# A change to a kernel

A Trainium2 kernel in raw Bass. Each change is traced through the code before it is run; then its result is given, and at the end why.

## The inputs

From the reference program:

~~~python
D_MODEL = 1024
BATCH = 1
SEQ = 256
DEPTH = 1
DEC_BATCH = 8
DEC_SEQ = 4
PAST_LEN = 2048
PAGE_SIZE = 128
D_MIX = D_MODEL
D_RET = D_MIX // 2
D_MOBA = D_MIX - D_RET
RET_HEADS = 4
RET_DK = D_RET // RET_HEADS
RET_DV = D_RET // RET_HEADS
RET_CHUNK = 128
MOBA_HEADS = 8
MOBA_HD = D_MOBA // MOBA_HEADS
MOBA_BLOCK = 256
MOBA_TOPK = 3
MOBA_Q_BLOCK = 64
N_EXPERTS = 32
TOP_K = 4
D_FF = D_MODEL
SWIGLU_LIMIT = 7.0
SWIGLU_ALPHA = 1.702
ROPE_BASE = 10000.0
EPS = 1e-5
D_IN = 4 * D_RET + 3 * D_MOBA
SPLIT_POINTS = (D_RET, 2 * D_RET, 3 * D_RET, 4 * D_RET, 4 * D_RET + D_MOBA, 4 * D_RET + 2 * D_MOBA)
NEG = -1e30
kernel_name = 'hymba_retention_moba_moe_step'
_drawn_inputs = setup_inputs
def setup_inputs(seed: int = 0) -> dict:
    key = jax.random.key(seed)
    ks = jax.random.split(key, 18)
    f32 = jnp.float32
    n_pages = PAST_LEN // PAGE_SIZE
    n_used = DEC_BATCH * n_pages
    n_phys = n_used + n_used // 4
    def nrm(k, shape, s):
        return jax.random.normal(k, shape, f32) * s
    return {
        'x_prompt': nrm(ks[0], (BATCH, SEQ, D_MODEL), 1.0),
        'x_sample': nrm(ks[1], (DEC_BATCH, DEC_SEQ, D_MODEL), 1.0),
        'cache_k': nrm(ks[2], (DEPTH, n_phys, PAGE_SIZE, MOBA_HEADS, MOBA_HD), 1.0),
        'cache_v': nrm(ks[3], (DEPTH, n_phys, PAGE_SIZE, MOBA_HEADS, MOBA_HD), 1.0),
        'state_ret': nrm(ks[4], (DEPTH, DEC_BATCH, RET_HEADS, RET_DK, RET_DV), 0.3),
        'page_table': jax.random.permutation(ks[5], n_phys)[:n_used].reshape(DEC_BATCH, n_pages).astype(jnp.int32),
        'norm1_g': 1.0 + nrm(ks[6], (DEPTH, D_MODEL), 0.02),
        'w_in': nrm(ks[7], (DEPTH, D_MODEL, D_IN), D_MODEL ** -0.5),
        'ret_norm_g': 1.0 + nrm(ks[8], (DEPTH, D_RET), 0.02),
        'w_out': nrm(ks[9], (DEPTH, D_MIX, D_MODEL), D_MIX ** -0.5),
        'norm2_g': 1.0 + nrm(ks[10], (DEPTH, D_MODEL), 0.02),
        'router_w': nrm(ks[11], (DEPTH, D_MODEL, N_EXPERTS), D_MODEL ** -0.5),
        'router_b': nrm(ks[12], (DEPTH, N_EXPERTS), 0.01),
        'w_gate_up': nrm(ks[13], (DEPTH, N_EXPERTS, D_MODEL, 2 * D_FF), D_MODEL ** -0.5),
        'b_gate_up': nrm(ks[14], (DEPTH, N_EXPERTS, 2 * D_FF), 0.01),
        'w_down': nrm(ks[15], (DEPTH, N_EXPERTS, D_FF, D_MODEL), D_FF ** -0.5),
        'b_down': nrm(ks[16], (DEPTH, N_EXPERTS, D_MODEL), 0.01),
        'final_norm_g': 1.0 + nrm(ks[17], (D_MODEL,), 0.02),
    }
def setup_inputs(seed=0):
    import zlib
    import numpy as np
    out = dict(_drawn_inputs(seed))
    spreads = {}
    factors = {'b_gate_up': 8.0, 'b_down': 8.0, 'final_norm_g': 2.853}
    for name, (base, spread) in spreads.items():
        noise = np.random.default_rng([zlib.crc32(name.encode()), seed]).standard_normal(out[name].shape)
        drawn = base * np.exp(spread * noise) if base else spread * noise
        out[name] = __import__('jax').numpy.asarray(drawn.astype(out[name].dtype))
    for name, factor in factors.items():
        out[name] = (out[name] * factor).astype(out[name].dtype)
    return out
~~~

## The kernel

This version passes the check below. Parts that the changes do not touch are left out, as marked.

~~~python
from contextlib import ExitStack
import numpy as np
import concourse.bass as bass
from concourse import mybir
F32 = mybir.dt.float32
I32 = mybir.dt.int32
U32 = mybir.dt.uint32
ALU = mybir.AluOpType
ACT = mybir.ActivationFunctionType
AXX = mybir.AxisListType.X
P = 128
D = 1024
KC = D // P
# ... lines 14 to 18 left out
TOK = LP + NS
# ... lines 20 to 57 left out
    half = 64
# ... lines 59 to 106 left out
class Ring:
# ... lines 108 to 114 left out
    def filled(self, instruction):
        instruction.then_inc(self.full, 1)
        self.n += 1
        return self.n
# ... lines 119 to 129 left out
def build_kernel(nc, t, table, outs):
    with ExitStack() as ctx:
# ... lines 132 to 136 left out
        arena = ctx.enter_context(nc.sbuf_tensor("arena", [P, WORDS], F32))
        psum = ctx.enter_context(nc.psum_tensor("psum", [P, 8, 512], F32))
# ... lines 139 to 149 left out
        x_sb = at(DN + 4096, TILES, D)
# ... lines 151 to 166 left out
        gain = at(cur, 28); cur += 28
# ... lines 168 to 199 left out
        MX = cur; cur += 2304
        mix_t = at(MX, KC, TOK)
        gain2_in = at(SR + 256, 256)
        q_own = at(MX + D, 2, 4, NS)
        k_rows = at(MX + D + 256, 2 * PAGES).bitcast(U32)
        v_pages = at(MX + D + 288, 2 * SEQS, 8)
        v_first = at(MX + D + 416, 2 * SEQS)
# ... lines 207 to 221 left out
        down_slot = [at(a, 4, D) for a in SLOT_AT]
# ... lines 223 to 232 left out
        y = at(SR, TILES, D)
        f_gain = at(SR + 3072, D)
        h2_t = at(HT, KC, TOK)
        hn = at(Z, TILES, D)
        out2 = at(Z + 3072, D)
# ... lines 238 to 254 left out
        squares = at(HT, D)
# ... lines 256 to 275 left out
        before = at(RW + 154, 2, 64)
# ... lines 277 to 306 left out
        win_in = [sem(f"win_in{i}") for i in range(3)]
# ... lines 308 to 313 left out
        state_in, y_in, y_s_in, fg_in, bias_in = map(sem, ("state_in", "y_in", "y_s_in", "fg_in", "bias_in"))
        a_full, a_empty, d_full, d_empty = map(sem, ("a_full", "a_empty", "d_full", "d_empty"))
# ... lines 316 to 322 left out
        o_evac = [sem(f"o_evac{i}") for i in range(2)]
# ... lines 324 to 329 left out
        wo_full, y_zero, y_ready, y_std, y_rstd, hn_ready = map(sem, (
            "wo_full", "y_zero", "y_ready", "y_std", "y_rstd", "hn_ready"))
# ... lines 332 to 351 left out
        mark = {}
# ... lines 353 to 364 left out
        def _(pe):
            A = Ring((0, 1), a_full, a_empty)
            V = Ring((2, 3), d_full, d_empty)
            mm, tr = nc.tensor.matmul, nc.tensor.transpose
            def transposes(ring, blocks, rows=P):
# ... lines 370 to 376 left out
                return ring.filled(last)
            def evacuated(marks):
                for ring, n in marks:
                    pe.wait_ge(ring.empty, n)
# ... lines 381 to 394 left out
            V.filled(last)
# ... lines 396 to 403 left out
            pe.wait_ge(a_empty, n_x)
            pe.wait_ge(d_empty, V.n)
            def sample_part(b):
                if b == 0:
                    pe.wait_ge(win_in[0], 16)
# ... lines 409 to 415 left out
                return A.filled(last)
# ... lines 417 to 431 left out
            def prompt_part(b, tile, amid=None):
                units = UNITS_IN[2 * b + tile]
                first = sum(UNITS_IN[0:2 * b + tile])
                if tile == 0 and b:
                    pe.wait_ge(win_in[b % 3], 16 * (b // 3 + 1))
# ... lines 437 to 439 left out
                for k in range(KC):
                    last = mm(psum[:, bank, :], h_t[:, k, tile * P:(tile + 1) * P],
                              w[:, k, :], start=k == 0, stop=k == KC - 1)
                    if k == KC - 1:
                        n = A.filled(last)
# ... lines 445 to 448 left out
                    if k == 3 and amid is not None:
                        value_set(amid)
# ... lines 451 to 456 left out
            mark["q_sample"] = (a_full, sample_part(0), q_bank)
            prompt_part(0, 0)
            mq = prompt_part(0, 1)
            mark["block0"] = (a_full, A.n)
# ... lines 461 to 463 left out
            mark["block1"] = (a_full, A.n)
            mark["z1"] = [(a_empty, mk)]
            pe.wait_ge(a_empty, mq)
            slot_transposes(0)
            prompt_part(2, 0)
            pe.wait_ge(a_empty, mk)
# ... lines 470 to 472 left out
            pe.wait_ge(a_empty, mkt[2])
# ... lines 474 to 479 left out
            mark["block2"] = (a_full, A.n)
            mark["z2"] = [(a_empty, mv)]
# ... lines 482 to 484 left out
            mark["block3"] = (a_full, A.n)
            mark["z3"] = [(a_empty, n_rq)]
# ... lines 487 to 489 left out
            mark["block4"] = (a_full, A.n)
            mark["z4"] = [(a_empty, n_rk)]
# ... lines 492 to 498 left out
            def own_transposes(g):
# ... lines 500 to 506 left out
                own_done[g] = V.filled(last)
            def value_set(n):
                seq, half = n // 2, n % 2
                g, s = seq // 4, seq % 4
                bank = 6 + seq % 2
                if half == 0:
                    if seq == 0:
                        pe.wait_ge(s_evac, 8)
                    elif seq >= 2:
                        pe.wait_ge(o_evac[seq % 2], seq // 2)
                if s == 0:
                    pe.wait_ge(a_empty, pt_done[g, half])
                pe.wait_ge(v_in[n % 3], 16 * (n // 3 + 1))
                pt = pt_sb(g, half)
                for r in range(8):
                    j = r % 4
                    last = mm(psum[NS * j:NS * (j + 1), bank, :], pt[:, r, s::4], v_raw(n)[:, r, :],
                              start=half == 0 and r < 4, stop=half == 1 and r >= 4, skip_group_check=True)
                last.then_inc(v_used, 1)
            def sum_groups(g):
                pe.wait_ge(o_evac[0], 2 * g + 2)
                pe.wait_ge(o_evac[1], 2 * g + 2)
                pe.wait_ge(mvs_ready, 1)
                pe.wait_ge(d_empty, own_done[g])
                V.wait_empty(pe)
                for s in range(4):
                    mm(psum[NS * s:NS * (s + 1), V.bank(), :], pt_own[0:NS, g, s::4], mv_s[0:NS, :],
                       start=True, stop=False, skip_group_check=True)
                for s in range(4):
                    last = mm(psum[NS * s:NS * (s + 1), V.bank(), :], const("expert"), o_raw(g)[:, s, :],
                              start=False, stop=True, skip_group_check=True)
                summed[g] = V.filled(last)
                mark[f"sum{g}"] = (d_full, summed[g])
                mark[f"o_norm{g}"] = (d_empty, summed[g])
# ... lines 541 to 547 left out
            mark["block5"] = (a_full, A.n)
            mark["z5"] = [(a_empty, n_rv)]
# ... lines 550 to 552 left out
            for u in range(6):
# ... lines 554 to 561 left out
                V.filled(last)
# ... lines 563 to 565 left out
                elif u == 3:
                    value_set(0)
            value_set(1)
            prompt_part(6, 0, 2)
            value_set(3)
            prompt_part(6, 1, 4)
            n_rg = sample_part(6)
            mark["block6"] = (a_full, A.n)
            mark["z6"] = [(a_empty, n_rg)]
            value_set(5)
# ... lines 576 to 579 left out
            value_set(6)
            pe.wait_ge(a_empty, A.n)
            pe.wait_ge(d_empty, V.n)
            for half, ring in ((0, A), (1, V)):
# ... lines 584 to 596 left out
                ring.filled(last)
            mark["prompt_o"] = [(A.full, A.n), (V.full, V.n)]
            value_set(7)
# ... lines 600 to 602 left out
            sum_groups(0)
# ... lines 604 to 611 left out
            o_transposes(0)
            value_set(8)
            pe.wait_ge(qdec_ready, 1)
            rt.append((A, transposes(A, [q_dec[:, 0, c, :] for c in range(4)])))
            rt.append((V, transposes(V, [q_dec[0:NS, 1, c, :] for c in range(4)], NS)))
            mark["ret_t"] = [(A.full, A.n), (V.full, V.n)]
            value_set(9)
            evacuated(rt[-2:])
            sc = []
            for tile in range(3):
                w = COLS[tile]
                lo = tile * P
                V.wait_empty(pe)
                for h in range(RH):
                    last = mm(psum[0:w, V.bank(), h * w:(h + 1) * w], rk_t[:, h, lo:lo + w],
                              rq_t[:, h, lo:lo + w], start=True, stop=True)
                sc.append(V.filled(last))
            mark["sc"] = (d_full, sc[2])
            pe.wait_ge(kdec_ready, 1)
            for tile, ring in ((0, A), (1, V)):
                ring.wait_empty(pe)
                for h in range(RH):
                    last = mm(psum[:, ring.bank(), h * P:(h + 1) * P], k_dec[:, tile, h, :],
                              z_rv[:, tile, h * P:(h + 1) * P], start=True, stop=True)
                n = ring.filled(last)
                if tile == 0:
                    n_st1 = n
                    mark["st1"] = (a_empty, n)
            value_set(10)
            def output_part(tile, half, bank, chunks):
                for k in chunks:
                    last = mm(psum[:, bank, :], mix_t[:, k, tile * P:(tile + 1) * P],
                              win[:, (7 + half) % 3, k, :], start=k == 4, stop=k == 3,
                              skip_group_check=True)
                return last
            def output_sample(half):
                A.wait_empty(pe)
                for k in range(KC):
                    for j in range(4):
                        last = mm(psum[NS * j:NS * (j + 1), A.bank(), 0:P], mix_t[:, k, LP:TOK],
                                  win[:, (7 + half) % 3, k, j * P:(j + 1) * P],
                                  start=k == 0, stop=k == KC - 1)
                mark[f"w_out_s{half}"] = (a_empty, A.filled(last))
            def retention_output(tile):
                A.wait_empty(pe)
                for h in range(RH):
                    o = psum[:, A.bank(), h * P:(h + 1) * P]
                    last = mm(o, sc_p[:, tile, h, :], z_rv[:, tile, h * P:(h + 1) * P],
                              start=True, stop=tile == 0, skip_group_check=True)
                    if tile == 1:
                        last = mm(o, qd_t[:, h, :], st1[:, h, :], start=False, stop=True,
                                  skip_group_check=True)
                mark[f"ret_out{tile}"] = (a_empty, A.filled(last))
            def sample_retention_output():
                A.wait_empty(pe)
                o = [psum[NS * h:NS * (h + 1), A.bank(), 0:P] for h in range(RH)]
                for h in range(RH):
                    mm(o[h], sc_s[0:NS, h, :], z_rv[0:NS, 2, h * P:(h + 1) * P],
                       start=True, stop=False, skip_group_check=True)
                for s in range(SEQS):
                    for h in range(RH):
                        last = mm(o[h], qdm_flat[:, h, NS * s:NS * (s + 1)], state[:, s, h, :],
                                  start=False, stop=s == SEQS - 1, skip_group_check=True)
                A.filled(last)
            pe.wait_ge(d_empty, sc[2])
            pe.wait_ge(state_in, 16)
            sample_retention_output()
            pe.wait_ge(a_empty, n_st1)
            retention_output(0)
            retention_output(1)
            value_set(11)
            def sample_state(h):
                pe.wait_ge(vblk_ready, h + 1)
                for half in range(2):
                    V.wait_empty(pe)
                    last = mm(psum[:, V.bank(), :], k_dec[0:NS, 2, h, :],
                              v_blk[0:NS, 4 * half:4 * half + 4, :], start=True, stop=True)
                    V.filled(last)
                mark[f"vblk{h}"] = (V.full, V.n)
            attention, retention = range(4, 8), range(4)
            pe.wait_ge(win_in[1], 16 * 3)
            sample_state(0)
            output_part(0, 0, 4, attention)
            value_set(12)
            sample_state(1)
            pe.wait_ge(own_ready, 1)
            output_part(1, 0, 5, attention)
# ... lines 699 to 717 stand in the diff
                    j = k % 4
                    last = mm(psum[E * j:E * (j + 1), 4 + tile, P:P + w], rw[:, k, :],
                              h2_t[:, k, H2[tile]:H2[tile] + w], start=k < 4, stop=k >= 4, skip_group_check=True)
                return last
            def logits_sum(tile):
                w = COLS[tile]
                mm(psum[0:w, LOGITS[tile], E * tile:E * (tile + 1)], lg_t[:, H2[tile]:H2[tile] + w], const("expert"),
                   start=True, stop=True).then_inc(lg_full, 1)
            def turn_y(ring, tile, k0):
                transposes(ring, [y[:, tile, k * P:(k + 1) * P] for k in range(k0, k0 + 4)])
# ... lines 728 to 736 stand in the diff
            output_sample(1)
            pe.wait_ge(y_ready, 1)
# ... lines 739 to 748 stand in the diff
            logits(0, range(KC)).then_inc(lg_part, 1)
            output_part(1, 1, 7, range(6, 8))
            pe.wait_ge(lg_copied, 1)
            logits_sum(0)
            logits_sum(2)
            pe.wait_ge(y_ready, 3)
            turn_y(A, 1, 0)
            output_part(1, 1, 7, range(0, 3))
            pe.wait_ge(a_empty, A.n)
            logits(1, range(4))
            output_part(1, 1, 7, range(3, 4)).then_inc(wo_full, 1)
            mark["w_out"] = (wo_full, 4)
            stay_busy(384)
            pe.wait_ge(y_ready, 4)
            turn_y(V, 1, 4)
            stay_busy(256)
            pe.wait_ge(d_empty, V.n)
            logits(1, range(4, KC)).then_inc(lg_part, 1)
            stay_busy(128)
            pe.wait_ge(lg_copied, 2)
            logits_sum(1)
            pe.wait_ge(late_in, 32)
            def count(tile, lhs, src, **flags):
                return mm(psum[:, 6, E * tile:E * (tile + 1)], lhs, picked[:, src, :],
                          skip_group_check=True, **flags)
            pe.wait_ge(picked_ready, 2)
            count(0, earlier, 0, start=True, stop=True)
            count(1, ones, 0, start=False, stop=False)
            count(2, ones, 0, start=False, stop=False)
            count(2, earlier, 2, start=False, stop=False)
            stay_busy(512)
            stay_busy(128)
            pe.wait_ge(picked_ready, 3)
            count(1, earlier, 1, start=False, stop=True)
            count(2, ones, 1, start=False, stop=True).then_inc(rank_full, 1)
            for tile in range(TILES):
                last = mm(psum[:, 0, 0:E], ones, picked[:, tile, :], start=tile == 0, stop=tile == TILES - 1)
            last.then_inc(rank_full, 1)
            stay_busy(256)
            def gather(n, kk, first=False):
                pe.wait_ge(sel_ready, n + 1)
                home, at_col = (FIRST_XT, 0) if first and kk else ((6, 7), 2 * P * kk)
                for m in range(2):
                    for bank in range(2):
                        cols = slice(512 * bank + 256 * kk + m, 512 * bank + 256 * (kk + 1), 2)
# ... lines 794 to 797 left out
                    for bank in range(2):
                        cols = slice(512 * bank + 256 * kk + m, 512 * bank + 256 * (kk + 1), 2)
                        o = psum[:, home[bank], at_col + P * m:at_col + P * (m + 1)]
                        rows = slice(NS * bank, NS * (bank + 1))
# ... lines 802 to 858 left out
            def pair(n, landed, ahead):
# ... lines 860 to 862 left out
                for e in range(2):
                    lhs = slice(SLOTS * e, SLOTS * (e + 1))
# ... lines 865 to 909 left out
            def last_pair(n, landed):
                pe.wait_ge(xt_ready, n + 1)
                pe.wait_ge(esel_ready, n + 1)
                def gates(e):
                    lhs = slice(SLOTS * e, SLOTS * (e + 1))
# ... lines 915 to 1005 left out
        def _(act):
            A = Ring((0, 1), a_full, a_empty)
# ... lines 1008 to 1022 left out
            def evacuate_scaled(dst, w, tile, chunks, gains):
                A.wait_full(act)
                for n, k in enumerate(chunks):
                    ins = copy(dst[:, k, tile * P:tile * P + w],
                               psum[:, A.bank(), n * w:(n + 1) * w], scale=gains[:, k:k + 1])
                A.emptied(ins)
# ... lines 1029 to 1035 left out
            def square(tile):
                r = COLS[tile]
                act.wait_ge(x_in[tile], 16)
                link(nc.scalar.activation(at(MX, D)[0:r], x_sb[0:r, tile, :], ACT.Square,
                                          accum_out=stat[0:r, tile:tile + 1]))
            def square_root(tiles):
                nc.scalar.activation(stat[:, 3 + tiles.start:3 + tiles.stop], stat[:, tiles], ACT.Sqrt,
                                     scale=1.0 / D, bias=const("eps")).then_inc(x_rms, 1)
            square(2)
            square_root(slice(2, 3))
# ... lines 1046 to 1048 left out
            evacuate_scaled(h_t, P, 0, range(4), gain)
            evacuate_scaled(h_t, P, 1, range(4), gain)
            evacuate_scaled(h_t, NS, 2, range(KC), gain)
            square(0)
            square(1)
            square_root(slice(0, 2))
# ... lines 1055 to 1063 left out
            def probabilities(g):
                act.wait_ge(soft_bias, g + 1)
                for b in range(8):
                    s = s_raw[:, g, 256 * b:256 * (b + 1)]
                    ins = nc.scalar.activation(s, s, ACT.Exp, bias=sm[:, g, 24 + b:25 + b],
                                               scale=SCALE, accum_out=sm[:, g, 40 + b:41 + b])
                ins.then_inc(probs_ready, 1)
                nc.scalar.activation(own_s[:, g, :], own_s[:, g, :], ACT.Exp,
                                     bias=sm[:, g, 32:33], scale=SCALE,
                                     accum_out=sm[:, g, 48:49]).then_inc(own_probs, 1)
# ... lines 1074 to 1080 left out
            def evacuate_sequence(seq):
                act.wait_ge(v_used, 2 * seq + 2)
                copy(o_raw(seq // 4)[:, seq % 4, :], psum[:, 6 + seq % 2, :]).then_inc(o_evac[seq % 2], 1)
# ... lines 1084 to 1096 left out
            act.wait_ge(a_empty, A.n)
# ... lines 1098 to 1105 left out
            evacuate_t(mk_t, 0)
            evacuate_t(mk_t, 1)
            evacuate_t(mk_t, 2)
            evacuate_block(z[:, 2], 1)
            evacuate_scores(3)
            evacuate_sample(z[0:NS, 2, 2, :])
            act.wait_ge(a_empty, A.n)
            copy(mv_s[0:NS, :], z[0:NS, 2, 2, :]).then_inc(mvs_ready, 1)
            evacuate_block(z[:, 0])
            evacuate_scores(4)
            evacuate_block(z[:, 0], 1)
            evacuate_scores(5)
            evacuate_sample(z[0:NS, 0, 2, :])
            act.wait_ge(mk_stored, 32)
            evacuate_block(z[:, 1])
            evacuate_scores(6)
            evacuate_block(z[:, 1], 1)
            evacuate_scores(7)
            evacuate_sample(z[0:NS, 1, 2, :])
            evacuate_block(z_rv)
            probabilities(0)
            evacuate_block(z_rv, 1)
            evacuate_sample(z_rv[0:NS, 2, :])
            for part in range(4):
                evacuate_pt(0, part)
            act.wait_ge(p_bias, 1)
            for b in range(MH):
                ins = nc.scalar.activation(s_prompt[:, b, :], s_prompt[:, b, :], ACT.Exp,
                                           bias=pm[:, 16 + b:17 + b], scale=SCALE,
                                           accum_out=pm[:, 32 + b:33 + b])
            for h in range(MH):
                s = s_prompt[:, 8 + 2 * h:10 + 2 * h, :]
                ins = nc.scalar.activation(s, s, ACT.Exp, bias=pm[:, 24 + h:25 + h], scale=SCALE,
                                           accum_out=pm[:, 40 + h:41 + h])
            ins.then_inc(p_exp, 1)
            evacuate_sequence(0)
            evacuate_block(z_rg)
            evacuate_block(z_rg, 1)
            evacuate_sample(z_rg[0:NS, 2, :])
# ... lines 1145 to 1153 stand in the diff
            evacuate_t(rq_t, 2)
            evacuate_t(rk_t, 0)
            evacuate_pt(1, 2)
            evacuate_pt(1, 3)
            evacuate(qd_t.rearrange("p h t -> p (h t)"))
            evacuate_sequence(4)
            evacuate(st1.rearrange("p h t -> p (h t)"))
            act.wait_ge(qdec_ready, 1)
            act.wait_ge(kdec_ready, 1)
            wait_all(act, mark["z6"])
            wait_all(act, mark["ret_t"])
            nc.scalar.activation(sig_g, z_rg.rearrange("p t (h d) -> p t h d", h=RH),
                                 ACT.Sigmoid).then_inc(sig_ready, 1)
            nc.scalar.activation(stat[:, 63:64], const("eps"), ACT.Sqrt)
            def evacuate_summed(tile):
                A.wait_full(act)
                for h in range(RH):
                    ins = nc.scalar.activation(ret_o[:, tile, h, :], psum[:, A.bank(), h * P:(h + 1) * P],
                                               ACT.Identity, accum_out=pm[:, 4 * tile + h:4 * tile + h + 1])
                A.emptied(ins)
            def squares_of(tile):
                r = COLS[tile]
                for h in range(RH):
                    c = 4 * tile + h
                    ins = nc.scalar.activation(squares_ret[0:r, tile, h, :], ret_o[0:r, tile, h, :],
                                               ACT.Square, bias=pm[0:r, 12 + c:13 + c],
                                               accum_out=stat[0:r, 24 + c:25 + c])
                return ins
            evacuate_sample(ret_o[0:NS, 2].rearrange("p h d -> p (h d)"))
            evacuate_summed(0)
            act.wait_ge(mean_ready, 1)
            squares_of(0)
            evacuate_summed(1)
            squares_of(2)
            act.wait_ge(mean_ready, 2)
            link(squares_of(1))
            nc.scalar.activation(stat[:, 36:48], stat[:, 24:36], ACT.Sqrt, scale=1.0 / P,
                                 bias=const("eps")).then_inc(std_ready, 1)
            evacuate_sequence(6)
            evacuate_scaled(mix_t, P, 0, range(4), gain[:, 16:20])
            evacuate_scaled(mix_t, NS, 2, range(4), gain[:, 16:20])
            def root(n, tile):
# ... lines 1196 to 1198 left out
                nc.scalar.activation(stat[:, 12 + tile:13 + tile], stat[:, 9 + tile:10 + tile], ACT.Sqrt,
                                     scale=1.0 / D, bias=const("eps")).then_inc(y_std, 1)
# ... lines 1201 to 1225 left out
            link(nc.scalar.activation(stat[:, 19:20], stat[:, 18:19], ACT.Identity, scale=1.0 / D,
                                      bias=const("eps")))
            act.wait_ge(y_ready, 4)
            link(nc.scalar.activation(hn[:, 1, 512:D], y[:, 1, 512:D], ACT.Square, accum_out=stat[:, 10:11]))
            nc.scalar.activation(stat[:, 13:14], stat[:, 10:11], ACT.Sqrt, scale=1.0 / D,
# ... lines 1231 to 1234 left out
            def gathered(n, chunks=range(KC)):
                act.wait_ge(xt_full, n + 1)
                for k in chunks:
                    ins = copy(xt[:, k, :], psum[:, 6 + k // 4, P * (k % 4):P * (k % 4 + 1)],
                               scale=gain[:, 20 + 4 * (k % 2) + k // 2:21 + 4 * (k % 2) + k // 2])
# ... lines 1240 to 1256 left out
            def last_pair(n):
# ... lines 1258 to 1265 left out
                nc.scalar.activation(stat[:, 63:64], stat[:, 9:10], ACT.Sqrt, scale=1.0 / D, bias=const("eps"))
# ... lines 1267 to 1271 left out
            def gathered_first():
                act.wait_ge(xt_first, 1)
                for k in range(4):
# ... lines 1275 to 1277 left out
                    ins = copy(xt[:, k, :], psum[:, (6, FIRST_XT[0])[k // 2], P * (k % 2):P * (k % 2 + 1)],
                               scale=gain[:, 20 + 4 * (k % 2) + k // 2:21 + 4 * (k % 2) + k // 2])
# ... lines 1280 to 1291 left out
            def root_last(tile, total):
                nc.scalar.activation(stat[:, 53 + tile:54 + tile], total, ACT.Sqrt,
                                     scale=1.0 / D, bias=const("eps")).then_inc(sq_ready, 1)
# ... lines 1295 to 1305 left out
        def _(dve):
# ... lines 1307 to 1321 left out
            def evacuate_scaled(dst, w, tile, chunks, gains):
                V.wait_full(dve)
                for n, k in enumerate(chunks):
                    ins = v.tensor_scalar(dst[:, k, tile * P:tile * P + w],
                                          psum[:, V.bank(), n * w:(n + 1) * w],
                                          gains[:, k:k + 1], None, ALU.mult)
                V.emptied(ins)
# ... lines 1329 to 1333 left out
            evacuate(gain, width=28)
            dve.wait_ge(pages_in, 16)
            for s in range(4):
                part = slice(32 * s, 32 * (s + 1))
                ins = v.tensor_scalar(k_rows[part].rearrange("p (g n) -> p g n", g=2),
                                      page_all[part].rearrange("p (g s n) -> p s g n", g=2, s=4)[:, s],
                                      32.0, const("lane")[part, 0:1], ALU.mult, ALU.add)
# ... lines 1341 to 1344 left out
            evacuate_scaled(h_t, P, 0, range(4, 8), gain)
            evacuate_scaled(h_t, P, 1, range(4, 8), gain)
# ... lines 1347 to 1366 left out
            v.tensor_scalar(v_rows, v_first, const("lane")[:, 1:2], None, ALU.add).then_inc(v_rows_ready, 1)
# ... lines 1368 to 1375 left out
            def choose(g):
# ... lines 1377 to 1388 left out
                link(v.tensor_tensor(gt, gt, eq, ALU.add))
                link(v.reduce_sum(w[:, 16:24], gt, axis=AXX))
                link(v.tensor_scalar(bias, w[:, 16:24], 2.5, NEG, ALU.is_gt, ALU.mult))
                link(v.tensor_tensor(peak, peak, bias, ALU.add))
# ... lines 1393 to 1396 left out
                v.tensor_scalar(bias, bias, w[:, 32:33], None, ALU.add).then_inc(soft_bias, 1)
            def evacuate_sequence(seq):
                dve.wait_ge(v_used, 2 * seq + 2)
                v.tensor_copy(o_raw(seq // 4)[:, seq % 4, :], psum[:, 6 + seq % 2, :]).then_inc(o_evac[seq % 2], 1)
            def normalise(g):
                V.wait_full(dve)
                V.emptied(v.tensor_scalar(o_sb[g], psum[:, V.bank(), :], sm[:, g, 51:52], None, ALU.mult))
            def heads_to_mix(g):
                V.wait_full(dve)
                ps = psum[:, V.bank(), :].rearrange("p (c s h i) -> p c s h i", c=4, s=4, h=MH)
                for c in range(4):
                    for u in range(2):
                        dst = mix_t[64 * u:64 * (u + 1), 4 + c, LP + 16 * g:LP + 16 * (g + 1)]
# ... lines 1410 to 1425 left out
            v.tensor_tensor(own_s.rearrange("p g t -> p (g t)"), psum[:, 5, 0:2 * NS],
                            const("own_mask"), ALU.add).then_inc(own_ready, 1)
# ... lines 1428 to 1432 left out
            def rotate(w, waits):
# ... lines 1434 to 1441 left out
                link(v.tensor_tensor(x2, x2, turn_1, ALU.add))
# ... lines 1443 to 1447 left out
            for u in range(6):
                V.wait_full(dve)
                if u < 2:
                    ins = v.tensor_tensor(s_prompt[:, 4 * u:4 * u + 4, :],
                                          psum[:, V.bank(), :].rearrange("p (b t) -> p b t", b=4),
                                          causal.unsqueeze(1).broadcast_to([P, 4, P]), ALU.add)
                else:
# ... lines 1455 to 1458 left out
                    ins = v.tensor_tensor(dst[:, :, 1, :], src[:, :, 1, :],
                                          causal.unsqueeze(1).broadcast_to([P, 2, P]), ALU.add)
# ... lines 1461 to 1482 left out
            V.emptied(v.tensor_copy(mix_t[:, 6:8, 0:LP],
# ... lines 1484 to 1487 left out
            normalise(0)
# ... lines 1489 to 1509 left out
                                      const("decay_s")[0:NS], ALU.mult))
            V.wait_full(dve)
            dve.wait_ge(*mark["st1"])
            for h in range(RH):
                ins = v.scalar_tensor_tensor(st2[:, h, :], st1[:, h, :], GAMMA[h] ** P,
                                             psum[:, V.bank(), h * P:(h + 1) * P], ALU.mult, ALU.add)
            dve.wait_ge(d_empty, V.emptied(ins))
            dve.sem_inc(st2_ready, 1)
            def new_states(h):
                for half in range(2):
                    V.wait_full(dve)
                    s = state[:, 4 * half:4 * half + 4, h, :]
                    V.emptied(v.scalar_tensor_tensor(
                        s, s, GAMMA[h] ** 4, psum[:, V.bank(), :].rearrange("p (s d) -> p s d", s=4),
                        ALU.mult, ALU.add))
            tm = tmp.rearrange("p t h d -> p (t h) d")
            zg = z_rg.rearrange("p t (h d) -> p (t h) d", h=RH)
            sg = sig_g.rearrange("p t h d -> p (t h) d")
            dve.wait_ge(sig_ready, 1)
            link(v.tensor_tensor(sg, sg, zg, ALU.mult))
            red = pm[:, 0:12]
            sums, means = (pm[:, a:a + 12].rearrange("p (t h) -> p t h", t=TILES) for a in (0, 12))
            def gated(tiles, wide):
                v.tensor_scalar(means[:, tiles], sums[:, tiles], -1.0 / P, None, ALU.mult).then_inc(mean_ready, 1)
                dve.wait_ge(mean_ready, 1 if wide == 2 else 2)
                link(v.tensor_tensor(tmp[:, tiles], ret_o[:, tiles],
                                     means[:, tiles].unsqueeze(3).broadcast_to([P, wide, RH, P]), ALU.add))
                link(v.tensor_tensor(tmp[:, tiles], tmp[:, tiles], sig_g[:, tiles], ALU.mult))
            dve.wait_ge(*mark["ret_out0"])
            link(v.reduce_sum(pm[0:NS, 8:12], ret_o[0:NS, 2], axis=AXX))
            gated(slice(0, TILES, 2), 2)
            dve.wait_ge(*mark["ret_out1"])
            gated(slice(1, 2), 1)
            dve.wait_ge(std_ready, 1)
            link(v.reciprocal(red, stat[:, 36:48]))
            v.tensor_tensor(tm, tm, red.unsqueeze(2).broadcast_to([P, 12, P]), ALU.mult)\
                .then_inc(ret_ready, 1)
            evacuate_sequence(5)
            dve.wait_ge(state_in, 16)
# ... lines 1549 to 1563 stand in the diff
            def turned(tile):
# ... lines 1565 to 1572 stand in the diff
            dve.wait_ge(st2_stored, 16)
            turned(0)
            dve.wait_ge(y_s_in, 16)
            dve.wait_ge(*mark["w_out_s0"])
            v.tensor_tensor(y[0:NS, 2, lo], out_s0[0:NS, :], y[0:NS, 2, lo], ALU.add)
            dve.wait_ge(*mark["w_out_s1"])
            v.tensor_tensor(y[0:NS, 2, hi], out_s1[0:NS, :], y[0:NS, 2, hi], ALU.add).then_inc(y_ready, 1)
            dve.wait_ge(wo_full, 3)
            v.tensor_tensor(y[:, 1, lo], psum[:, 5, :], y[:, 1, lo], ALU.add).then_inc(y_ready, 1)
            inverse(1, 2)
            def one_hot(n, slots, first, gated):
                dst = selg if gated else sel
                wide = [P, TILES, 2, SLOTS]
                r = rankm[:, :, bass.ds(first, 2)].unsqueeze(3).broadcast_to(wide)
                i = slots.unsqueeze(1).unsqueeze(1).broadcast_to(wide)
                if not gated:
                    v.tensor_tensor(dst, i, r, ALU.is_equal).then_inc(sel_ready, 1)
                    return
                v.tensor_tensor(dst, i, r, ALU.is_equal).then_inc(selg_eq, 1)
                dve.wait_ge(selg_eq, n + 1)
                w = gates[:, :, bass.ds(first, 2)].unsqueeze(3).broadcast_to(wide)
                v.tensor_tensor(dst, dst, w, ALU.mult).then_inc(selg_ready, 1)
            dve.wait_ge(moe_zero, 1)
            dve.wait_ge(router_in, 32)
            dve.wait_ge(late_in, 32)
            for n, tile in enumerate((0, 2, 1)):
                w = COLS[tile]
                if n == 2:
                    dve.wait_ge(wo_full, 4)
                    v.tensor_tensor(y[:, 1, hi], psum[:, 7, :], y[:, 1, hi], ALU.add).then_inc(y_ready, 1)
                    turned(1)
                    inverse(2, 1)
                    dve.wait_ge(lg_part, 2)
                    v.tensor_copy(lg_t[:, H2[1]:H2[1] + P], psum[:, 5, P:2 * P]).then_inc(lg_copied, 1)
                dve.wait_ge(lg_full, n + 1)
                dve.wait_ge(y_rstd, n + 1)
                link(v.scalar_tensor_tensor(lg[0:w, tile, :], psum[0:w, LOGITS[tile], E * tile:E * (tile + 1)],
                                            stat[0:w, 15 + tile:16 + tile], rb[0:w, :], ALU.mult, ALU.add))
                link(v.max(top_v[:, tile, :], lg[:, tile, :]))
# ... lines 1612 to 1624 left out
            link(v.tensor_scalar(picked_off, picked, -BIG, BIG, ALU.mult, ALU.add))
            dve.wait_ge(moe_zero, 2)
            dve.wait_ge(rank_full, 1)
            v.tensor_tensor(rankm[:, :, 0:E], psum[:, 6, 0:3 * E].rearrange("p (t e) -> p t e", t=3),
                            picked_off, ALU.add).then_inc(rank_ready, 1)
# ... lines 1630 to 1659 left out
            def pair(n, ahead, gates_of_both_first=False):
                for e in range(2):
# ... lines 1662 to 1671 left out
                    v.scalar_tensor_tensor(l_sb, l_sb, 1.0, g_sb, ALU.add, ALU.mult)\
# ... lines 1673 to 1680 left out
            def added(n):
                for i in range(5):
# ... lines 1683 to 1688 left out
                    v.tensor_tensor(dst, got, dst, ALU.add).then_inc(comb_added, 1)
# ... lines 1690 to 1695 left out
            for k in range(4, KC):
                if k == 6:
                    dve.wait_ge(xt_full, 1)
                ins = v.tensor_scalar(xt[:, k, :], psum[:, (7, FIRST_XT[1])[k // 2 - 2], P * (k % 2):P * (k % 2 + 1)],
                                      gain[:, 20 + 4 * (k % 2) + k // 2:21 + 4 * (k % 2) + k // 2], None, ALU.mult)
# ... lines 1701 to 1728 left out
            with dve.If(more > 0):
# ... lines 1730 to 1733 left out
                for d in (1, 2, 4, 8, 16, 32):
                    link(v.tensor_copy(a, b))
                    link(v.tensor_tensor(a[:, d:64], b[:, d:64], b[:, 0:64 - d], ALU.add))
# ... lines 1737 to 1774 left out
            final_norm(2, 1, y_out[:, 1, lo], psum[:, TAIL_BANKS[1][0], :], f_gain[:, lo])
            v.scalar_tensor_tensor(y_out[:, 1, hi], psum[:, TAIL_BANKS[1][1], :], stat[:, 54:55], f_gain[:, hi],
                                   ALU.mult, ALU.mult).then_inc(yo_ready, 1)
        @block.gpsimd
        def _(pool):
# ... lines 1780 to 1842 left out
            g_.tensor_tensor(rw, rw, gain[:, 8:16].unsqueeze(2).broadcast_to([P, KC, E]), ALU.mult)\
                .then_inc(rw_ready, 1)
            wait_all(pool, mark["ret_mix"])
# ... lines 1846 to 1854 left out
        def _(sp):
# ... lines 1856 to 1865 left out
            def load_block(b):
# ... lines 1867 to 1870 left out
                sp.dma_start(win[:, b % 3], src).then_inc(win_in[b % 3], 16)
# ... lines 1872 to 1893 left out
            def load_part(e, part, slot):
                if part < 4:
                    src = w_gu[e] if isinstance(e, int) else w_gu[bass.ds(e, 1)].rearrange("a d f -> (a d) f")
                    src, dst = src[256 * part:256 * (part + 1), :], gate_slot[slot]
                else:
                    src = w_dn[e] if isinstance(e, int) else w_dn[bass.ds(e, 1)].rearrange("a d f -> (a d) f")
                    src, dst = src[512 * (part - 4):512 * (part - 3), :], down_slot[slot]
                sp.dma_start(dst, src.rearrange("(p m) n -> p m n", p=P)).then_inc(wt_in[slot], 16)
            def load_turn(t):
                load_part(t // PARTS, t % PARTS, t % RING)
            sp.wait_ge(kdec_ready, 1)
            sp.dma_start(rw, t["router_w"][0].rearrange("(k p) e -> p k e", p=P)).then_inc(router_in, 16)
            sp.dma_start(rb, t["router_b"][0:1].partition_broadcast(P).rearrange("p a e -> p (a e)"))\
                .then_inc(router_in, 16)
            sp.wait_ge(*mark["sum0"])
            sp.dma_start(y[:, 0:2, :], x_p).then_inc(y_in, 16)
            sp.wait_ge(v_used, V_SETS - 2)
            load_turn(0)
            sp.wait_ge(v_used, V_SETS - 1)
            load_turn(1)
            sp.wait_ge(v_used, V_SETS)
            load_turn(2)
            sp.wait_ge(*mark["o_norm1"])
            a = table["iota"][0]
            sp.dma_start(at(LT, 448), t["shape_consts"][:, a:a + 448]).then_inc(late_in, 16)
            a, n = table["ones"]
            sp.dma_start(ones, t["shape_consts"][:, a:a + n]).then_inc(late_in, 16)
            sp.wait_ge(y_zero, 1)
            sp.dma_start(y[0:NS, 2, :], x_s).then_inc(y_s_in, 16)
            sp.wait_ge(st2_ready, 1)
            sp.wait_ge(ret_ready, 1)
            sp.wait_ge(*mark["vblk3"])
            load_turn(3)
            load_turn(4)
            sp.wait_ge(state_stored, 16)
            for b in range(2):
                sp.dma_start(bgu[E * b:E * (b + 1)],
                             t["b_gate_up"][0].rearrange("e (g b c) -> b e g c", g=2, b=2)[b]).then_inc(bias_in, 16)
            load_turn(5)
            sp.wait_ge(moe_zero, 1)
            sp.dma_start(out2[0:E, :], t["b_down"][0]).then_inc(bias_in, 16)
            sp.wait_ge(wo_full, 3)
            load_turn(6)
            sp.wait_ge(*mark["w_out"])
            load_turn(7)
            sp.wait_ge(rank_full, 2)
            sp.wait_ge(gates_ready, 1)
            load_turn(8)
            TURN, TURNS = 36, 4
            with sp.Fori(0, TURNS) as i:
                for u in range(TURN):
                    part = RING + u
                    sp.wait_ge(w_used, i * TURN + (u + 1))
                    load_part(i * 6 + part // PARTS, part % PARTS, part % RING)
            for part in range(RING + TURNS * TURN, E * PARTS):
                sp.wait_ge(w_used, part - RING + 1)
                in_pair = part - 2 * PARTS * (PAIRS - 1)
                if in_pair < 0:
                    load_turn(part)
                elif in_pair == 2 * PARTS - 1:
                    src = w_dn[E - 1][512:1024, :].rearrange("(p m) n -> p m n", p=P)
                    sp.dma_start(down_slot[part % RING][:, 0:2], src[:, 0:2]).then_inc(half_in, 16)
                    sp.dma_start(down_slot[part % RING][:, 2:4], src[:, 2:4]).then_inc(wt_in[part % RING], 16)
                else:
                    load_part(E - 2 + LAST_PAIR[in_pair] // PARTS, LAST_PAIR[in_pair] % PARTS, part % RING)
            sp.dma_start(f_gain, t["final_norm_g"].partition_broadcast(P)).then_inc(fg_in, 16)
            more = extra_pairs(sp)
            with sp.If(more > 0):
                sp.wait_ge(work_ready, 1)
                with sp.Fori(PAIRS, more + PAIRS) as n:
                    e = sp.value_load(work_i[0:1, 0, bass.ds(n - PAIRS, 1)], min_val=0, max_val=E - 2)
                    for part in range(2 * PARTS):
                        sp.wait_ge(w_used, n * 12 + max(0, part - RING + 1))
                        load_part(e + part // PARTS, part % PARTS, part % RING)
            with sp.Else():
                sp.nop()
            sp.wait_ge(yo_ready, 1)
            for j in range(4):
                sp.dma_start(outs[1].rearrange("s i d -> (s i) d")[:, 256 * j:256 * (j + 1)],
                             y_out[NS * j:NS * (j + 1), 2, 0:256]).then_inc(stored, 16)
            out_p = outs[0][0].rearrange("(t p) d -> p t d", p=P)
            sp.wait_ge(yo_ready, 2)
            sp.dma_start(out_p[:, 0, :], y_out[:, 0, :]).then_inc(stored, 16)
            for half in range(2):
# ... lines 1978 to 2003 left out
~~~

## The check

Each version is built for the chip and then run in the instruction-level simulator with its race detector on. The run must end, and the outputs must be finite and agree with the reference within bounds. A version can fail by a data race, a semaphore race, a deadlock, NaN or inf, wrong values, a read of memory that it has not written, or a refusal by the build. The simulator fills memory that was never written with NaN and refuses most reads of bytes that still belong to an earlier tile. The race detector takes semaphore waits and drains, with what follows from them, as order. Queue order serves between TensorE's matmuls and transposes, except in the row-tile case below; on another engine it does not order a compute instruction's write after an earlier compute instruction's read, whatever the distance. It also counts as data races, when nothing orders them, two engines on one PSUM bank and 32-partition quadrant, reads included; two matmuls from different row tiles of one tiling mode into one bank and quadrant; and two Pool instructions in which different Q7 cores both read or both write the same 16 partitions, the cores being counted from each operand's start partition. A wait on an engine's compute instruction covers its earlier compute instructions. Most reads of SBUF or PSUM bytes last written under another tensor's name are refused, padding included.

## Change 1, to the kernel above

~~~diff
--- before.py
+++ after.py
@@ -699,19 +699,24 @@
             value_set(13)
             sample_state(2)
             value_set(14)
-            pe.wait_ge(o_evac[0], 4)
-            pe.wait_ge(win_in[2], 16 * 3)
-            output_part(0, 1, 6, attention)
-            value_set(15)
-            sample_state(3)
-            sum_groups(1)
             pe.wait_ge(ret_ready, 1)
             ret_mix = []
             for tile, ring in ((0, A), (1, V), (2, A)):
                 r = COLS[tile]
                 ret_mix.append((ring, transposes(ring, [tmp[0:r, tile, c, :] for c in range(4)], r)))
             mark["ret_mix"] = [(r.full, n) for r, n in ret_mix]
+            pe.wait_ge(o_evac[0], 4)
+            pe.wait_ge(win_in[2], 16 * 3)
+            output_part(0, 1, 6, attention)
+            value_set(15)
+            evacuated(ret_mix[:1])
+            output_part(0, 0, 4, retention).then_inc(wo_full, 1)
+            sum_groups(1)
+            output_part(0, 1, 6, retention).then_inc(wo_full, 1)
+            sample_state(3)
             o_transposes(1)
+            evacuated(ret_mix[1:2])
+            output_part(1, 0, 5, retention).then_inc(wo_full, 1)
             def logits(tile, chunks):
                 w = COLS[tile] + (NS if tile == 0 else 0)
                 for k in chunks:
@@ -728,9 +733,6 @@
             def stay_busy(columns):
                 mm(psum[:, 1, 0:columns].rearrange("p (a b) -> p a b", b=64), ident,
                    ident[:, 0:64].unsqueeze(1).broadcast_to([P, columns // 64, 64]), start=True, stop=True)
-            evacuated(ret_mix[:1])
-            output_part(0, 0, 4, retention).then_inc(wo_full, 1)
-            output_part(0, 1, 6, retention).then_inc(wo_full, 1)
             pe.wait_ge(a_empty, A.n)
             pe.wait_ge(d_empty, V.n)
             output_sample(0)
@@ -739,10 +741,9 @@
             turn_y(A, 0, 0)
             turn_y(V, 0, 4)
             n_0 = (A.n, V.n)
-            output_part(1, 0, 5, retention).then_inc(wo_full, 1)
+            output_part(1, 1, 7, range(4, 6))
             pe.wait_ge(y_ready, 2)
             n_2 = transposes(A, [y[0:NS, 2, k * P:(k + 1) * P] for k in range(KC)], NS)
-            output_part(1, 1, 7, range(4, 6))
             pe.wait_ge(rw_ready, 1)
             pe.wait_ge(d_empty, n_0[1])
             pe.wait_ge(a_empty, n_2)
@@ -1145,9 +1146,9 @@
             evacuate_sequence(2)
             for u in range(0, 6, 2):
                 evacuate(pt_prompt[:, 4 * u:4 * u + 4, :].rearrange("p b t -> p (b t)"))
+            probabilities(1)
             A.wait_full(act)
             A.emptied(copy(mix_t[:, 4:6, 0:LP], psum[:, A.bank(), :].rearrange("p (c w) -> p c w", c=2)))
-            probabilities(1)
             evacuate_pt(1, 0)
             evacuate_pt(1, 1)
             evacuate_t(rq_t, 0)
@@ -1549,15 +1550,17 @@
             new_states(0)
             new_states(1)
             new_states(2)
+            lo, hi = slice(0, 512), slice(512, D)
+            evacuate_scaled(mix_t, P, 1, range(4), gain[:, 16:20])
             evacuate_sequence(7)
+            normalise(1)
+            dve.wait_ge(y_in, 16)
+            dve.wait_ge(wo_full, 1)
+            v.tensor_tensor(y[:, 0, lo], psum[:, 4, :], y[:, 0, lo], ALU.add)
             new_states(3)
             dve.wait_ge(d_empty, V.n)
             dve.sem_inc(state_new, 1)
-            normalise(1)
-            evacuate_scaled(mix_t, P, 1, range(4), gain[:, 16:20])
             heads_to_mix(1)
-            dve.wait_ge(y_in, 16)
-            lo, hi = slice(0, 512), slice(512, D)
             def inverse(n, tile):
                 dve.wait_ge(y_std, n + 1)
                 v.reciprocal(stat[:, 15 + tile:16 + tile], stat[:, 12 + tile:13 + tile]).then_inc(y_rstd, 1)
@@ -1565,8 +1568,6 @@
                 V.wait_full(dve)
                 V.emptied(v.tensor_copy(h2_t[:, 4:8, H2[tile]:H2[tile] + P],
                                         psum[:, V.bank(), :].rearrange("p (c w) -> p c w", c=4)))
-            dve.wait_ge(wo_full, 1)
-            v.tensor_tensor(y[:, 0, lo], psum[:, 4, :], y[:, 0, lo], ALU.add)
             dve.wait_ge(wo_full, 2)
             v.tensor_tensor(y[:, 0, hi], psum[:, 6, :], y[:, 0, hi], ALU.add).then_inc(y_ready, 1)
             inverse(0, 0)
~~~

### Trace

1. Hunks in order.
 - PE: the `ret_ready` wait and the three `tmp` transposes (A, V, A) move ahead of `value_set(15)`. `output_part(0,0,4,retention)`, `output_part(0,1,6,retention)` and `output_part(1,0,5,retention)`, with their `wo_full` increments, move up around `sum_groups(1)`. `sample_state(3)` now follows `sum_groups(1)`.
 - PE: the old retention calls in front of `output_sample(0)` go.
 - PE: the old bank 5 call after `turn_y` goes, and chunks 4 to 5 in bank 7 move up, ahead of the `y_ready` 2 wait and the tile 2 transposes.
 - ACT: `probabilities(1)` moves before the copy into `mix_t[:, 4:6]`.
 - DVE: `evacuate_scaled(mix_t, P, 1)`, `normalise(1)`, the `y_in` wait and the `y[:, 0, lo]` add move before `new_states(3)`.

2. V ring: do fills and drains still agree? PE fills states 0, 1, 2 (two fills each), the tile 1 transposes, the group 1 sum, state 3, then `o_transposes(1)`. DVE drains `new_states` 0 to 2, `evacuate_scaled(... 1 ...)`, `normalise(1)`, `new_states(3)`, `heads_to_mix(1)`. The sequences agree item for item.

3. A ring: PE fills tile 0, then tile 2. ACT runs `evacuate_sequence(6)`, scaled tile 0, scaled tile 2. Sequence 6 needs `v_used` 14, which `value_set(13)` supplies before the new transposes. It is the fourth increment of `o_evac[0]`, so `pe.wait_ge(o_evac[0], 4)` is met.

4. Can the early `ret_ready` wait lock? DVE raises `ret_ready` before `evacuate_sequence(5)`, from `std_ready` and retention outputs that PE issued before `value_set(11)`. Sequence 7 on DVE needs `v_used` 16. `value_set(15)` waits for nothing that DVE does after it, and DVE's preceding drain is already filled. The `wo_full` 1 wait on DVE stands after `normalise(1)`. PE increments it before `sum_groups(1)`, needing only ACT's tile 0 evacuation. No cycle.

5. PSUM and operands of the moved matmuls. Bank 4 starts at k=4 in the attention half and stops at k=3. DVE reads it after `wo_full` 1, and the next PE writer there, `logits(0, ...)`, comes after `y_ready`, which follows that read. Bank 5 needs `mix_t` chunks 0 to 3 of tile 1: `evacuated(ret_mix[1:2])` supplies them. Bank 7's previous reader is sequence 7, which `pe.wait_ge(o_evac[1], 2 * g + 2)` (4) in `sum_groups(1)` orders.

6. ACT swap: the next A drain after the prompt copy is `evacuate_pt(1, 0)`, so that bank's reuse remains guarded by the ring. DVE's position for `choose(1)` is in left-out lines; nothing printed makes it depend on this copy.

7. `wo_full` keeps values 1, 2, 3, 4 for the same parts. Who else waits on it? SP has `sp.wait_ge(wo_full, 3)` then `load_turn(6)`. Formerly the third increment came after `output_sample(0)` and `output_sample(1)` on PE, so value 3 covered both. Now it comes before both.

8. What does turn 6 overwrite? `SLOT_AT` is left out, but a slot is 4*1024 = 4096 words per partition, the same as one `win` block (8*512). The waits show the mapping: turns 0, 1, 2 follow the last three value sets (three `v_raw` buffers of 4096 words). Turn 5 follows `state_stored` (`state`, 8*4*128 = 4096). Turn 7 follows `mark["w_out"]`, the last use of `win[2]`. Turn 6 following `wo_full` 3 fits `win[1]`, holding W_out half 0: (7+0)%3 = 1.

9. `output_sample(0)` reads `win[:, (7 + half) % 3, k, ...]`, thus `win[1]`, for k 0 to 7. It is issued after the third increment, after `pe.wait_ge(a_empty, A.n)` and `pe.wait_ge(d_empty, V.n)`. SP's nearest earlier waits are `vblk3`, `state_stored` and `moe_zero` 1. The first two come from work that does not follow `output_sample(0)`. The Pool lines raising `moe_zero` are left out; the one printed wait nearby is `mark["ret_mix"]`, also earlier. On the printed lines the weight DMA can land while these matmuls read, with no order.

10. Related place: `mark["o_norm1"]` now has a lower V count than `vblk3`. SP's loads into `LT` and `ones` after it no longer imply that state 3 was drained. Whether those bytes overlap `v_blk` or `k_dec` is left out, so this remains only a second suspicion of the same kind.

11. Weighing: ring counts, bank reuse and progress hold up. The unguarded access is the `load_turn(6)` DMA against `output_sample(0)`'s read of `win[1]`, released by a `wo_full` value that no longer covers it. The slot address is inferred from sizes and waits. The race detector is expected to report it, ahead of any wrong value. Forecast: a data race.

Verdict before the run: it fails with a data race (chance of passing: 8 in 100).

### Result

The version failed with a data race.

~~~text
RaceCondition: Single-core race (core 0)
WRITE(arena) without proper synchronization with prior op READ(arena) which is PE instruction #1319, but this WRITE is only synchronized with PE instructions through #1318. The current op is SDMA packets on HWDGE queue of SP (qSPDynamicHW) engines 0,1,2,3,4,5,6,7,8,9,10,11,12,13,14,15 (#38 on engine 0).
Prior Instruction I-1775 :  PE Matmult wait:S[a_empty]>=51 out=[dt.float32@psum_set:[[4096, 32], [1, 128]]] in=[dt.float32@arena_set+4096:[[53184, 128], [1, 128]], dt.float32@arena_set+50106:[[53184, 128], [1, 32]]] start_tensor_calc=True stop_tensor_calc=False tile_size=(128, 32) tile_position=(0, 0) 
Current Instruction I-4660 :  SP DMACopy wait:S[wo_full]>=3 out=[dt.float32@arena_set+4096:[[53184, 128], [1, 4096]]] in=[dt.float32@w_gate_up_set+2097152:[[4096, 128], [1, 4096]]] queue=qSPDynamicHW mode=Copy oob_is_err=True cce_op=AluOpType.bypass single_packet=False ant_dge_precooked=True  update:S[wt_in6]+=16
~~~

## Trying a fix

Steps 7 to 9 found it: the prior READ, PE #1319, is the first `output_sample(0)` matmul on `win[1]` at `arena_set+4096`. The current WRITE, `load_turn(6)` (`wt_in6`), waited for `wo_full` 3, covering PE only through #1318. Waiting for `mark["w_out_s0"]` covers all those reads.

~~~diff
--- before.py
+++ after.py
@@ -1934,5 +1934,5 @@
             sp.wait_ge(moe_zero, 1)
             sp.dma_start(out2[0:E, :], t["b_down"][0]).then_inc(bias_in, 16)
-            sp.wait_ge(wo_full, 3)
+            sp.wait_ge(*mark["w_out_s0"])
             load_turn(6)
             sp.wait_ge(*mark["w_out"])
~~~

The mark is reached only after the filled sample bank is drained, so it covers every matmul of `output_sample(0)` and the earlier bank 5 part. DVE already waits on it, and nothing before that drain needs turn 6, so a new deadlock is unlikely. The `LT` and `ones` loads stand earlier in SP's order and drew no report. What remains is a later fault hidden by this one, likely in left-out Pool lines behind `mark["ret_mix"]`. Chance of passing: 86 in 100.

The patched version passed the check.

The run confirms that SP's wait was the fault and that no later one was hidden, so the forecast's guess at left-out Pool lines was not borne out; the patched version was not run on a chip. The patch cures the race and leaves the moved work in place. The mark counts on `a_empty`, so turn 6 also waits for ACT's drain, slightly more than the reads need.

## Why change 1 failed

The check's ordering rule decides: a wait on an engine's compute instruction covers its earlier compute instructions, and no later ones. Before the change, the third `wo_full` increment, on `output_part(1, 0, 5, retention)`, stood after both `output_sample` calls on PE, so it protected their reads.

A chip could be harmed too. The Trainium skill's DMA page puts a DMA's semaphore waits on the issuing sequencer, and the one placed on this DMA, `wo_full` 3, can be met before `output_sample(0)` is issued. PE meanwhile waits on `a_empty` and `d_empty` before those reads, so expert weights may replace W_out first (not run).

The trace in hindsight. Steps 7 to 9 decided it, and they hold: the old position of increment 3, the (7+0)%3 = 1 buffer, and the later read in `output_sample(0)`.

Step 8 inferred the slot address, because `SLOT_AT` is left out. The message confirms it: both accesses start at +4096, and the source offset 2097152 = 1024*2048 is expert 1, part 0, which is turn 6. Step 9 left `moe_zero` open. The message shows that neither it nor any other earlier SP wait orders the read.

The second suspicion, `mark["o_norm1"]` in step 10, rested on unseen addresses. The patched version keeps that order and passes, so it is no race under this check. The ring and progress reasoning of steps 2 to 6 is likewise consistent with that pass.

To carry over. When an instruction that increments a semaphore is moved earlier on its queue, list every waiter on that value in all engines. For each one, check which reads and writes between the old and new positions it used to cover, especially before a DMA that reuses the buffer.
